# A change to a kernel

A Trainium2 kernel in raw Bass for eight cores. Each change is traced through the code before it is run; then its result is given, and at the end why.

## The inputs

From the reference program:

~~~python
D_MODEL = 1024
BATCH = 16
SEQ = 256
DEPTH = 1
DEC_BATCH = 8
DEC_SEQ = 1024
PAST_LEN = 512
GRID_W = 64
N_DIFF_HEADS = 6
DIFF_HEAD_DIM = 64
DIFF_V_DIM = 2 * DIFF_HEAD_DIM
N_FOURIER_HEADS = 4
FOURIER_HEAD_DIM = 64
D_FOURIER = N_FOURIER_HEADS * FOURIER_HEAD_DIM
D_ATTN = N_DIFF_HEADS * DIFF_V_DIM
D_MIX = D_FOURIER + D_ATTN
D_QK = N_DIFF_HEADS * 2 * DIFF_HEAD_DIM
D_IN = D_FOURIER + 2 * D_QK + D_ATTN
D_FF = 2816
CONV_W = 3
ROPE_THETA = 10000.0
EPS = 1e-6
Q_BLOCK = 128
def setup_inputs(seed: int = 0) -> dict:
    key = jax.random.key(seed)
    ks = jax.random.split(key, 26)
    f32 = jnp.float32
    def nrm(k, shape, s):
        return jax.random.normal(k, shape, f32) * s
    return {
        'x_prompt': nrm(ks[0], (BATCH, SEQ, D_MODEL), 1.0),
        'x_sample': nrm(ks[1], (DEC_BATCH, DEC_SEQ, D_MODEL), 1.0),
        'cache_k': nrm(ks[2], (DEC_BATCH, DEPTH, N_DIFF_HEADS, PAST_LEN, 2, DIFF_HEAD_DIM), 1.0),
        'cache_v': nrm(ks[3], (DEC_BATCH, DEPTH, N_DIFF_HEADS, PAST_LEN, DIFF_V_DIM), 1.0),
        'c': nrm(ks[4], (DEC_BATCH, D_MODEL), 1.0),
        'c_ctx': nrm(ks[5], (D_MODEL,), 1.0),
        'norm1_g': 1.0 + nrm(ks[6], (DEPTH, D_MODEL), 0.02),
        'norm2_g': 1.0 + nrm(ks[7], (DEPTH, D_MODEL), 0.02),
        'w_ada': nrm(ks[8], (DEPTH, D_MODEL, 6 * D_MODEL), 0.5 * D_MODEL ** -0.5),
        'b_ada': nrm(ks[9], (DEPTH, 6 * D_MODEL), 0.02),
        'w_in': nrm(ks[10], (DEPTH, D_MODEL, D_IN), D_MODEL ** -0.5),
        'q_norm_g': 1.0 + nrm(ks[11], (DEPTH, DIFF_HEAD_DIM), 0.02),
        'k_norm_g': 1.0 + nrm(ks[12], (DEPTH, DIFF_HEAD_DIM), 0.02),
        'lam_q1': nrm(ks[13], (DEPTH, DIFF_HEAD_DIM), 0.1),
        'lam_k1': nrm(ks[14], (DEPTH, DIFF_HEAD_DIM), 0.1),
        'lam_q2': nrm(ks[15], (DEPTH, DIFF_HEAD_DIM), 0.1),
        'lam_k2': nrm(ks[16], (DEPTH, DIFF_HEAD_DIM), 0.1),
        'subln_g': 1.0 + nrm(ks[17], (DEPTH, DIFF_V_DIM), 0.02),
        'w_out': nrm(ks[18], (DEPTH, D_MIX, D_MODEL), D_MIX ** -0.5),
        'w_gate': nrm(ks[19], (DEPTH, D_MODEL, D_FF), D_MODEL ** -0.5),
        'w_up': nrm(ks[20], (DEPTH, D_MODEL, D_FF), D_MODEL ** -0.5),
        'conv_w': nrm(ks[21], (DEPTH, CONV_W, D_FF), CONV_W ** -0.5),
        'conv_b': nrm(ks[22], (DEPTH, D_FF), 0.02),
        'w_down': nrm(ks[23], (DEPTH, D_FF, D_MODEL), D_FF ** -0.5),
    }
~~~

## The kernel

This version passes the check below. Parts that the changes do not touch are left out, as marked.

~~~python
import numpy as np
import ml_dtypes
import concourse.bass as bass
import concourse.mybir as mybir
from concourse.bass_utils import run_bass_kernel_spmd
from contextlib import ExitStack
F32 = mybir.dt.float32
BF16 = mybir.dt.bfloat16
AF = mybir.ActivationFunctionType
ALU = mybir.AluOpType
D = 1024
H = 6
DFF = 2816
NFC = DFF // 128
# ... lines 15 to 17 left out
NTOK = 1536
NV = 171
V_BADA, V_N1, V_N2, V_CS, V_CC, V_CW, V_CB, V_QG, V_KG, V_SG = 0, 48, 56, 64, 72, 80, 146, 168, 169, 170
def build_nc():
    nc = bass.Bass("TRN2", target_bir_lowering=False)
    def din(name, shape, dt=F32):
        return nc.dram_tensor(name, list(shape), dt, kind="ExternalInput").ap()
    def dout(name, shape, dt=F32):
        return nc.dram_tensor(name, list(shape), dt, kind="ExternalOutput").ap()
    xT = din("xT", [128, 3, 8, 512])
    ck = din("ck", [128, H, 512])
    cv = din("cv", [128, 4, 768])
# ... lines 30 to 33 left out
    w_out = din("w_out", [128, 8, D])
# ... lines 35 to 43 left out
    nkT = dout("nkT", [128, H, 512])
    nv = dout("nv", [2, H, 256, 128])
    es = ExitStack()
    with es:
        def sb(name, shape, dt=F32):
            return es.enter_context(nc.sbuf_tensor(name, list(shape), dt))
        def sem(name):
            return es.enter_context(nc.semaphore(name))
        ps_all = es.enter_context(nc.psum_tensor("ps_all", [128, 4096], F32))
        def bank(i, n=512, off=0):
# ... lines 54 to 60 stand in the diff
        sT = sb("sT", [128, 8, 2], BF16)
        lam_t = sb("lam_t", [128, 8])
        lamb = sb("lamb", [128, 256])
        epsc = sb("epsc", [128, 1])
        tmp16 = sb("tmp16", [128, 3, 16])
        dftc = sb("dftc", [128, 256], BF16)[:]
# ... lines 67 to 73 stand in the diff
            for s_ in shape[1:]:
                n *= s_
            if dt == F32:
                assert off + 4 * n <= ARENA_BYTES
                ap = arena[:, off // 4: off // 4 + n]
            else:
                assert off + 2 * n <= ARENA_BYTES
                ap = arena[:, off // 4: off // 4 + n // 2].bitcast(BF16)
            if len(shape) == 3:
                ap = ap.rearrange("p (a b) -> p a b", a=shape[1])
            elif len(shape) == 4:
                ap = ap.rearrange("p (a b c) -> p a b c", a=shape[1], b=shape[2])
            return ap
        x = [carve(b * 16384, [128, 8, 512]) for b in range(3)]
        hT = carve(49152, [128, 8, NTOK], BF16)
# ... lines 89 to 132 stand in the diff
        wu_r = [carve(R0 + 67584 + i * 4096 + 2048, [128, 8, 128], BF16) for i in range(NGU)]
        sq2 = [carve(R0 + 92160 + i * 1024, [128, 512], BF16) for i in range(3)]
        rstd2 = [carve(R0 + 95232 + i * 2048, [128, 512]) for i in range(2)]
        xn2 = [carve(R0 + 99328 + i * 2048, [128, 512]) for i in range(2)]
        t1f = [carve(R0 + 104448 + i * 6144, [128, NTOK]) for i in range(2)]
        wd_off = [116736, 122368, 67584 + 16896, 67584, 67584 + 5632, 67584 + 11264, 116736, 122368]
        wd = [carve(R0 + o_, [128, NFC, 128], BF16) for o_ in wd_off]
        neglam = lam_t[:, 5:6]
        sgs = lam_t[:, 6:7]
        d_vec, d_cbf, d_lamb = [sem("d_" + n) for n in ("vec", "cbf", "lamb")]
# ... lines 143 to 146 left out
        d_rope, d_dftc, d_dftp, d_dfts, d_vc, d_wout, d_ck = [
            sem("d_" + n) for n in ("rope", "dftc", "dftp", "dfts", "vc", "wout", "ck")]
# ... lines 149 to 157 left out
        ada_ev = sem("ada_ev")
# ... lines 159 to 180 left out
        v_eva = sem("v_eva")
        v_evd = sem("v_evd")
        v_cast = sem("v_cast")
        fu_mm = sem("fu_mm")
        fu_eva = sem("fu_eva")
        fu_evd = sem("fu_evd")
        f2_mm = sem("f2_mm")
        f2_eva = sem("f2_eva")
        f2_evd = sem("f2_evd")
# ... lines 190 to 205 stand in the diff
        sq2_ok = sem("sq2_ok")
        ss2_mm = sem("ss2_mm")
        ln2_ok = sem("ln2_ok")
# ... lines 209 to 223 left out
        for u, (m, b) in enumerate(order):
            units.append(("q", m, b, u))
            if (m, b) in ((5, 2), (7, 2), (9, 2), (11, 2)):
                units.append(("ada", 2 + (m - 5) // 2))
# ... lines 228 to 232 left out
        def rope_before(u):
            last = [x_ for x_ in range(6, u - 1) if order[x_][1] < 2 and x_ % 2 == u % 2]
            return rope_no(last[-1]) + 1 if last else 0
        def kp_no(u):
# ... lines 237 to 302 stand in the diff
            return (6 * f + i) % 8
        def taps(ap, a, e):
            return ap[:, 1024:1536].rearrange("p (s t) -> p s t", s=2)[:, :, a:e]
        def pe_program(h):
            def ada_part(j, slots, landed, done, bk):
                for qq in range(4):
                    h.wait_ge(landed[qq], done)
                    for c2 in range(2):
                        c = 2 * qq + c2
                        for k in range(8):
                            ins = h.matmul(bank(bk, 2, 2 * c), slots[qq][:, k, c2 * 128:(c2 + 1) * 128], sT[:, k, :], start=(k == 0), stop=(k == 7))
                    ins.then_inc(ada_mm, 1)
            def sumsq1(b):
                h.wait_ge(sq1_ok, 2 * b + 2)
                for k in range(8):
                    ins = h.matmul(bank(b), ones_bf, sq1[:, k, :], start=(k == 0), stop=(k == 7))
                ins.then_inc(ss1_mm, 1)
# ... lines 320 to 326 left out
            for t in range(NU + 4):
# ... lines 328 to 346 left out
                if step[0] == "q":
# ... lines 348 to 358 left out
                    for k in range(8):
                        ins = h.matmul(bank(u % 3), win_slots[g % 3][:, k, mc * 128:(mc + 1) * 128], hT[:, k, b * 512:(b + 1) * 512],
# ... lines 361 to 368 left out
            for i in range(12):
                B6, B7 = (6, 7) if i % 2 == 0 else (3, 4)
# ... lines 371 to 379 left out
                for k in range(8):
                    ins = h.matmul(bank(B7), hT[:, k, i * 128:(i + 1) * 128], win_slots[1][:, k, :], start=(k == 0), stop=(k == 7))
                ins.then_inc(v_mm, 1)
# ... lines 383 to 385 left out
            for i in range(12):
                if i == 3:
                    h.wait_ge(v_eva, 12)
                    h.wait_ge(v_evd, 12)
# ... lines 390 to 393 left out
                for fc in range(2):
                    ins = h.matmul(bank(i % 4, 256, fc * 256), xfT[:, fc, i * 128:(i + 1) * 128], dftc, start=True, stop=True)
                ins.then_inc(fu_mm, 1)
# ... lines 397 to 399 left out
            for n, (fc, tiles, table, ns, tok0, c0, ncol) in enumerate(f2):
# ... lines 401 to 407 left out
                for jl, j in enumerate(tiles):
                    for cs in range(2):
                        ins = h.matmul(bank(n % 4, ncol), u_tok[:, j, fc * 256 + cs * 128: fc * 256 + cs * 128 + 128],
# ... lines 411 to 488 stand in the diff
                b, m = j // 8, j % 8
                if j >= 4:
                    h.wait_ge(x1_ok, j - 3)
                for k in range(8):
                    ins = h.matmul(bank(j % 4), wout[:, k, m * 128:(m + 1) * 128], mixT[:, k, b * 512:(b + 1) * 512],
                                   start=(k == 0), stop=(k == 7))
                ins.then_inc(op_mm, 1)
# ... lines 496 to 499 left out
            def gate_block(f, b):
# ... lines 501 to 510 left out
                for k in range(8):
                    ins = h.matmul(bank(ffn_bank(f, b)), wg_r[f % NGU][:, k, :], hT[:, k, b * 512:(b + 1) * 512], start=(k == 0), stop=(k == 7))
                ins.then_inc(g_mm, 1)
            def up_block(f, b):
# ... lines 515 to 518 left out
                for k in range(8):
                    ins = h.matmul(bank(ffn_bank(f, 3 + b)), wu_r[f % NGU][:, k, :], hT[:, k, b * 512:(b + 1) * 512], start=(k == 0), stop=(k == 7))
# ... lines 521 to 533 left out
            for j in range(24):
# ... lines 535 to 540 left out
                for f in range(NFC):
# ... lines 542 to 545 left out
                    ins = h.matmul(bank(down_bank(j)), wd[d_][:, f, :], uT[:, f, b * 512:(b + 1) * 512], start=(f == 0), stop=(f == NFC - 1))
# ... lines 547 to 549 left out
        def act_program(h):
# ... lines 551 to 559 left out
            def h_odd(b):
# ... lines 561 to 565 left out
                for k in range(5, 8):
                    h.activation(out=hT[:, k, b * 512:(b + 1) * 512], in_=xn[b][:, k, :], func=AF.Identity,
                                 scale=G1[:, k, cnd:cnd + 1], bias=mods[:, 0, k, cnd:cnd + 1]).then_inc(h_a, 1)
# ... lines 569 to 579 left out
            for t in range(NU + 4):
                c_ = q_unit(t - 2)
                if c_ and c_[0] >= 2:
# ... lines 583 to 588 left out
                    h.activation(out=ln_r[r], in_=bank(3 + r), func=AF.Ln, bias=epsc[:]).then_inc(ln_ok, 1)
                    h.wait_ge(ln_ok, v + 1)
                    h.activation(out=ln_r[r], in_=ln_r[r], func=AF.Exp, scale=-0.5).then_inc(rs_ok, 1)
                s_ = q_unit(t - 1)
                if s_:
                    m, b, u = s_
                    h.wait_ge(pj_mm, u + 1)
                    if m < 2:
                        h.activation(out=xfT[:, m, b * 512:(b + 1) * 512], in_=bank(u % 3), func=AF.Copy).then_inc(xf_cp, 1)
                    else:
# ... lines 599 to 601 left out
                        h.activation(out=sq_r[u % 2], in_=bank(u % 3), func=AF.Square).then_inc(sq_ok, 1)
                if c_ and c_[0] >= 2:
                    m, b, u = c_
                    if b < 2:
# ... lines 606 to 608 left out
                        h.activation(out=qnb_r[u % 2], in_=qn_r[u % 2], func=AF.Copy).then_inc(cast_ok, 1)
                    elif m >= 8:
                        h.wait_ge(qn_ok, u - 5)
                        h.activation(out=kT_own[:, m - 8, 1024:1536], in_=kst_r[(m - 8) % 2], func=AF.Copy).then_inc(kc_ok, 1)
            for i in range(12):
# ... lines 614 to 620 stand in the diff
                        h.wait_ge(d_nv[i % 2], 16)
                    h.activation(out=vst_r[i % 2][:, 0:256], in_=bank(B6, 256), func=AF.Copy).then_inc(v_eva, 1)
            h.wait_ge(v_cast, 4)
            h.wait_ge(qk_ok, 24)
            for i in range(0, 12, 2):
                h.wait_ge(fu_mm, i + 1)
                h.activation(out=u_tok[:, i, :], in_=bank(i % 4), func=AF.Copy).then_inc(fu_eva, 1)
            for n, (fc, tiles, table, ns, tok0, c0, ncol) in enumerate(f2):
# ... lines 629 to 689 stand in the diff
                if b == 2:
                    h.wait_ge(xn2_ok, 8)
                h.activation(out=rstd2[b % 2], in_=bank(4 + b % 2), func=AF.Ln, scale=1.0 / D, bias=epsc[:]).then_inc(ln2_ok, 1)
                h.wait_ge(ln2_ok, b + 1)
                h.activation(out=rstd2[b % 2], in_=rstd2[b % 2], func=AF.Exp, scale=-0.5).then_inc(rs2_ok, 1)
            def h2_odd(b, k):
                cnd = 0 if b < 2 else 1
                h.wait_ge(xn2_ok, 8 * b + k + 1)
                h.activation(out=hT[:, k, b * 512:(b + 1) * 512], in_=xn2[k % 2], func=AF.Identity,
                             scale=G2[:, k, cnd:cnd + 1], bias=mods[:, 3, k, cnd:cnd + 1]).then_inc(h2_a, 1)
            for j in range(24):
# ... lines 701 to 704 left out
                h.activation(out=sq2[j % 3], in_=x[b][:, m, :], func=AF.Square).then_inc(sq2_ok, 1)
# ... lines 706 to 725 left out
        def dve_program(h):
# ... lines 727 to 776 left out
            for t in range(NU + 4):
                d = q_unit(t - 4)
                if d and d[0] >= 2 and d[1] < 2:
                    m, b, u = d
                    w = rope_no(u)
                    dst = qT if m < 8 else kT_own
                    hh = m - 2 if m < 8 else m - 8
# ... lines 784 to 786 left out
                    h.tensor_tensor(out=qn_r[r], in0=bank(5), in1=sinT[:, b * 512:(b + 1) * 512], op=ALU.mult).then_inc(t2_ok, 1)
                    h.wait_ge(t2_ok, w + 1)
                    h.tensor_tensor(out=dst[:, hh, b * 512:(b + 1) * 512], in0=t1_r[r], in1=qn_r[r], op=ALU.add).then_inc(qk_ok, 1)
                c_ = q_unit(t - 2)
                if c_ and c_[0] >= 2:
# ... lines 792 to 795 left out
                    if b == 2 and m < 8:
                        h.scalar_tensor_tensor(out=qT[:, m - 2, 1024:1536], in0=bank(u % 3), scalar=gcol, in1=ln_r[r], op0=ALU.mult, op1=ALU.mult).then_inc(qn_ok, 1)
                    elif b == 2:
# ... lines 799 to 801 left out
                        h.scalar_tensor_tensor(out=kst_r[m % 2], in0=bank(u % 3), scalar=gcol, in1=ln_r[r], op0=ALU.mult, op1=ALU.mult).then_inc(qn_ok, 1)
                    else:
                        w = rope_no(u)
                        if rope_before(u) > 0:
                            h.wait_ge(qk_ok, rope_before(u))
                        h.scalar_tensor_tensor(out=qn_r[r], in0=bank(u % 3), scalar=gcol, in1=ln_r[r], op0=ALU.mult, op1=ALU.mult).then_inc(qn_ok, 1)
                        h.wait_ge(qn_ok, u - 5)
# ... lines 809 to 819 stand in the diff
                        h.wait_ge(d_nv[i % 2], 16)
# ... lines 821 to 827 stand in the diff
                h.tensor_copy(out=u_tok[:, i, :], in_=bank(i % 4)).then_inc(fu_evd, 1)
            for n, (fc, tiles, table, ns, tok0, c0, ncol) in enumerate(f2):
# ... lines 830 to 879 stand in the diff
                h.wait_ge(rs2_ok, b + 1)
                if n >= 2 and k % 2 == 1:
                    h.wait_ge(h2_a, n // 2)
                if n >= 2 and k % 2 == 0:
                    h.wait_ge(h2_d, n // 2)
                h.tensor_tensor(out=xn2[k % 2], in0=x[b][:, k, :], in1=rstd2[b % 2], op=ALU.mult).then_inc(xn2_ok, 1)
                if k % 2 == 0:
                    h.wait_ge(xn2_ok, n + 1)
                    h.tensor_scalar(out=hT[:, k, b * 512:(b + 1) * 512], in0=xn2[0], scalar1=G2[:, k, cnd:cnd + 1],
                                    scalar2=mods[:, 3, k, cnd:cnd + 1], op0=ALU.mult, op1=ALU.add).then_inc(h2_d, 1)
            h.wait_ge(s_G, 2)
            for j in range(24):
# ... lines 892 to 894 left out
                h.scalar_tensor_tensor(out=x[b][:, m, :], in0=bank(j % 4), scalar=mods[:, 2, m, cnd:cnd + 1], in1=x[b][:, m, :],
                                       op0=ALU.mult, op1=ALU.add).then_inc(x1_ok, 1)
# ... lines 897 to 901 left out
            for f in range(NFC):
# ... lines 903 to 906 left out
                gs = ps_all[:, g0 * 512:g0 * 512 + 1024]
# ... lines 908 to 919 left out
            for j in range(24):
# ... lines 921 to 923 left out
                h.scalar_tensor_tensor(out=x[b][:, d_, :], in0=bank(down_bank(j)), scalar=mods[:, 5, d_, cnd:cnd + 1], in1=x[b][:, d_, :],
                                       op0=ALU.mult, op1=ALU.add).then_inc(y_ok, 1)
        def pool_program(h):
# ... lines 927 to 933 left out
            def load_win(g):
                if g >= 3:
                    h.wait_ge(pj_mm, last_unit(g - 3) + 1)
                h.dma_start(out=win_slots[g % 3], in_=w_in[g]).then_inc(d_win[g % 3], 16)
# ... lines 938 to 947 left out
            load_win(4)
            load_wa1(4)
            load_wa1(5)
# ... lines 951 to 957 stand in the diff
            h.wait_ge(v_cast, 4)
            h.wait_ge(d_nk[0], 48)
            h.wait_ge(d_nk[1], 48)
            h.wait_ge(kc_ok, 6)
            h.dma_start(out=wout, in_=w_out).then_inc(d_wout, 16)
            def load_gu(f):
                if f >= NGU:
# ... lines 965 to 971 stand in the diff
            for d_ in range(2):
                h.dma_start(out=wd[d_], in_=w_down[d_]).then_inc(d_wd[d_], 16)
            for f in range(NGU, NFC):
# ... lines 975 to 981 left out
        def sp_program(h):
            h.dma_start(out=vec[:], in_=vecT).then_inc(d_vec, 16)
            h.dma_start(out=cbf[:], in_=c_bf).then_inc(d_cbf, 16)
# ... lines 985 to 991 left out
            h.dma_start(out=ropeT, in_=c_rope).then_inc(d_rope, 16)
            h.dma_start(out=dftc, in_=c_dftc).then_inc(d_dftc, 16)
            h.dma_start(out=dftp, in_=c_dftp).then_inc(d_dftp, 16)
            for hh in range(H):
                h.wait_ge(qn_ok, kst_unit(hh) - 5)
                h.dma_start(out=nkT[:, hh, :], in_=kst_r[hh % 2]).then_inc(d_nk[hh % 2], 16)
            for ti in range(4):
                pi, tt = ti // 2, ti % 2
                h.wait_ge(v_eva, 9 + ti)
                h.wait_ge(v_evd, 9 + ti)
                h.dma_start(out=nv[pi, :, tt * 128:(tt + 1) * 128, :].rearrange("h s d -> s h d"),
                            in_=vst_r[ti % 2].rearrange("p (h d) -> p h d", d=128)).then_inc(d_nv[ti % 2], 16)
            h.wait_ge(v_mm, 12)
            h.wait_ge(qk_ok, 24)
            h.dma_start(out=dfts, in_=c_dfts).then_inc(d_dfts, 16)
# ... lines 1007 to 1015 left out
        def kst_unit(hh):
            return order.index((8 + hh, 2))
# ... lines 1018 to 1023 left out
def _consts():
    bf = ml_dtypes.bfloat16
    blk = np.zeros((128, 128), np.float32)
# ... lines 1027 to 1040 stand in the diff
    inv = 10000.0 ** (-np.arange(16) / 16.0)
    half = d // 32
    f = j % 16
# ... lines 1044 to 1048 left out
    rope = np.stack([cosT, sinT], 1).astype(np.float32)
# ... lines 1050 to 1052 left out
    for hh in range(2):
        C[hh * 64:(hh + 1) * 64, hh * 64:(hh + 1) * 64] = np.cos(a)
        Sn[hh * 64:(hh + 1) * 64, hh * 64:(hh + 1) * 64] = np.sin(a)
    dftc = np.concatenate([C, Sn], 1).astype(bf)
    def posdft(n):
# ... lines 1058 to 1061 left out
        return m.reshape(n // 128, 128, 2 * n).transpose(1, 0, 2).astype(bf)
    return dict(c_bf=cbf, c_rope=rope, c_dftc=dftc, c_dfts=posdft(1024), c_dftp=posdft(256))
_CACHE = {}
def _in_maps(inp):
    f = lambda a: np.ascontiguousarray(np.asarray(a, dtype=np.float32))
# ... lines 1067 to 1081 left out
    for i in range(NCORES):
        vt = np.zeros((128, NV), np.float32)
# ... lines 1084 to 1090 left out
        vt[:, V_QG] = np.tile(np.asarray(inp["q_norm_g"][0], np.float32), 2)
        vt[:, V_KG] = np.tile(np.asarray(inp["k_norm_g"][0], np.float32), 2)
# ... lines 1093 to 1114 left out
~~~

## The check

Each version is built for the chip and then run in the instruction-level simulator with its race detector on. The run must end, and the outputs must be finite and agree with the reference within bounds. A version can fail by a data race, a semaphore race, a deadlock, NaN or inf, wrong values, a read of memory that it has not written, or a refusal by the build. The simulator fills memory that was never written with NaN and refuses most reads of bytes that still belong to an earlier tile. The race detector takes semaphore waits and drains, with what follows from them, as order. Queue order serves between TensorE's matmuls and transposes, except in the row-tile case below; on another engine it does not order a compute instruction's write after an earlier compute instruction's read, whatever the distance. It also counts as data races, when nothing orders them, two engines on one PSUM bank and 32-partition quadrant, reads included; two matmuls from different row tiles of one tiling mode into one bank and quadrant; and two Pool instructions in which different Q7 cores both read or both write the same 16 partitions, the cores being counted from each operand's start partition. A wait on an engine's compute instruction covers its earlier compute instructions. Most reads of SBUF or PSUM bytes last written under another tensor's name are refused, padding included.

## Change 1, to the kernel above

~~~diff
--- before.py
+++ after.py
@@ -54,7 +54,7 @@
             return ps_all[:, i * 512 + off: i * 512 + off + n]
         vec = sb("vec", [128, NV])
         cbf = sb("cbf", [128, 4, 128], BF16)
-        blk64, ones_bf, mean128, perm = cbf[:, 0, :], cbf[:, 1, :], cbf[:, 2, :], cbf[:, 3, :]
+        blk64, ones_bf, ident, perm = cbf[:, 0, :], cbf[:, 1, :], cbf[:, 2, :], cbf[:, 3, :]
         mods = sb("mods", [128, 6, 8, 2])
         G1 = sb("G1", [128, 8, 2])
         G2 = sb("G2", [128, 8, 2])
@@ -67,7 +67,7 @@
         dftp = sb("dftp", [128, 2, 512], BF16)[:]
         lamjunk = sb("lamjunk", [128, 128])
         R0 = 73728
-        ARENA_BYTES = R0 + 129024
+        ARENA_BYTES = R0 + 129408
         arena = sb("arena", [128, ARENA_BYTES // 4])
         def carve(off, shape, dt=F32):
             n = 1
@@ -89,44 +89,48 @@
         mixT = hT
         wa0 = [carve(R0 + q * 4096, [128, 8, 256], BF16) for q in range(8)]
         sq1 = carve(R0 + 53248, [128, 8, 512], BF16)
-        xn = [carve(R0 + o_, [128, 8, 512]) for o_ in (36864, 86016, 102400)]
-        rstd1 = [carve(R0 + 118784 + b * 2048, [128, 512]) for b in range(3)]
+        xn = [carve(R0 + o_, [128, 8, 512]) for o_ in (36864, 86304, 102688)]
+        rstd1 = [carve(R0 + 119072 + b * 2048, [128, 512]) for b in range(3)]
         wa1 = [carve(R0 + q * 4096, [128, 8, 256], BF16) for q in range(4)]
-        V_own = carve(R0, [128, 12, 768], BF16)
-        qT = carve(R0 + 18432, [128, 6, NTOK], BF16)
-        kT_own = carve(R0 + 36864, [128, 6, NTOK], BF16)
-        xfT = carve(R0 + 55296, [128, 2, NTOK], BF16)
-        win_slots = [carve(R0 + 61440 + i * 8192, [128, 8, 512], BF16) for i in range(3)]
-        sq_r = [carve(R0 + 86016 + i * 1024, [128, 512], BF16) for i in range(2)]
-        qnb_r = [carve(R0 + 88064 + i * 1024, [128, 512], BF16) for i in range(2)]
-        ln_r = [carve(R0 + 90112 + i * 2048, [128, 512]) for i in range(2)]
-        qn_r = [carve(R0 + 94208 + i * 2048, [128, 512]) for i in range(2)]
-        t1_r = [carve(R0 + 98304 + i * 2048, [128, 512]) for i in range(2)]
-        ropeT = carve(R0 + 102400, [128, 2, 1024])
+        V_own = carve(R0, [128, 12, 6, 130], BF16)
+        qT = carve(R0 + 18720, [128, 6, NTOK], BF16)
+        kT_own = carve(R0 + 37152, [128, 6, NTOK], BF16)
+        xfT = carve(R0 + 55584, [128, 2, NTOK], BF16)
+        win_slots = [carve(R0 + 61728 + i * 8192, [128, 8, 512], BF16) for i in range(3)]
+        sq_r = [carve(R0 + 86304 + i * 1024, [128, 512], BF16) for i in range(2)]
+        qnb_r = [carve(R0 + 88352 + i * 1024, [128, 512], BF16) for i in range(2)]
+        ln_r = [carve(R0 + 90400 + i * 2048, [128, 512]) for i in range(2)]
+        qn_r = [carve(R0 + 94496 + i * 2048, [128, 512]) for i in range(2)]
+        t1_r = [carve(R0 + 98592 + i * 2048, [128, 512]) for i in range(2)]
+        ropeT = carve(R0 + 102688, [128, 2, 1024])
         cosT, sinT = ropeT[:, 0, :], ropeT[:, 1, :]
-        vst_r = [carve(R0 + 112640 + i * 3072, [128, 768]) for i in range(2)]
-        kst_r = [carve(R0 + 118784 + i * 2048, [128, 512]) for i in range(2)]
-        kT_cache = carve(R0 + 122880, [128, 6, 512], BF16)
-        V_cache = carve(R0 + 61440, [128, 4, 768], BF16)
-        dfts = carve(R0 + 67584, [128, 8, 2048], BF16)
-        u_tok = carve(R0 + 100352, [128, 12, 512], BF16)
-        E_r = [carve(R0 + 67584 + i * 2048, [128, 2, 512], BF16) for i in range(3)]
-        o3 = R0 + 73728
-        zcS = [carve(o3 + i * 2048, [128, 512]) for i in range(2)]; o3 += 4096
-        ocS = [carve(o3 + i * 2048, [128, 512]) for i in range(2)]; o3 += 4096
-        ofS = carve(o3, [128, 512]); o3 += 2048
-        osqS = carve(o3, [128, 512], BF16); o3 += 1024
-        olnS = carve(o3, [128, 512]); o3 += 2048
-        oP = o3
-        NPS = 3
-        zcP = [[carve(oP + (c * NPS + s_) * 1024, [128, 256]) for s_ in range(NPS)] for c in range(2)]; oP += 2 * NPS * 1024
-        ocP = [[carve(oP + (c * NPS + s_) * 1024, [128, 256]) for s_ in range(NPS)] for c in range(2)]; oP += 2 * NPS * 1024
-        ofP = [carve(oP + s_ * 1024, [128, 256]) for s_ in range(NPS)]; oP += NPS * 1024
-        oX = R0 + 55296
-        olnP = [carve(oX + s_ * 1024, [128, 256]) for s_ in range(NPS)]
-        osqP = [carve(oX + 3072 + s_ * 512, [128, 256], BF16) for s_ in range(NPS)]
-        wout = carve(R0 + 104448, [128, 8, D], BF16)
-        assert oP <= R0 + 104448
+        vst_r = [carve(R0 + 113024 + i * 3072, [128, 768]) for i in range(2)]
+        kst_r = [carve(R0 + 119168 + i * 2048, [128, 512]) for i in range(2)]
+        kT_cache = carve(R0 + 123264, [128, 6, 512], BF16)
+        V_cache = carve(R0 + 61728, [128, 4, 6, 130], BF16)
+        dfts = carve(R0 + 67968, [128, 8, 2048], BF16)
+        u_tok = carve(R0 + 100736, [128, 12, 512], BF16)
+        NE = 8
+        E_r = [carve(R0 + 67968 + i * 2048, [128, 2, 512], BF16) for i in range(NE)]
+        oS = R0 + 67968 + NE * 2048
+        OS = [carve(oS + i * 4128, [128, 8, 129]) for i in range(2)]
+        oS += 2 * 4128
+        w_r = [carve(oS + i * 2048, [128, 4, 128]) for i in range(2)]
+        oS += 2 * 2048
+        wsq = carve(oS, [128, 4, 128])
+        oS += 2048
+        on_r = [carve(oS + i * 1024, [128, 4, 128], BF16) for i in range(2)]
+        oS += 2 * 1024
+        rz = [carve(oS + i * 128, [128, 8]) for i in range(2)]
+        rho = [carve(oS + i * 128 + 32, [128, 4]) for i in range(2)]
+        rsq = [carve(oS + i * 128 + 48, [128, 4]) for i in range(2)]
+        ssq = [carve(oS + i * 128 + 64, [128, 4]) for i in range(2)]
+        vv = [carve(oS + i * 128 + 80, [128, 4]) for i in range(2)]
+        rs = [carve(oS + i * 128 + 96, [128, 4]) for i in range(2)]
+        tsc = [carve(oS + i * 128 + 112, [128, 4]) for i in range(2)]
+        oS += 256
+        assert oS <= R0 + 104736
+        wout = carve(R0 + 104736, [128, 8, D], BF16)
         uT = carve(R0, [128, NFC, NTOK], BF16)
         NGU = 6
         wg_r = [carve(R0 + 67584 + i * 4096, [128, 8, 128], BF16) for i in range(NGU)]
@@ -190,16 +194,21 @@
         qk_mm = sem("qk_mm")
         e_ok = sem("e_ok")
         av_mm = sem("av_mm")
-        ab_a = sem("ab_a")
-        ab_d = sem("ab_d")
-        fz = sem("fz")
-        fzl = sem("fzl")
-        fo = sem("fo")
-        f_of = sem("f_of")
+        s_ones = sem("s_ones")
+        o_mm = sem("o_mm")
+        o_ev = sem("o_ev")
+        f_rz = sem("f_rz")
+        f_rho = sem("f_rho")
+        f_rsq = sem("f_rsq")
+        f_w = sem("f_w")
         f_sq = sem("f_sq")
-        f_mm = sem("f_mm")
+        f_ss = sem("f_ss")
+        f_vv = sem("f_vv")
         f_ln = sem("f_ln")
         f_rs = sem("f_rs")
+        f_t = sem("f_t")
+        f_on = sem("f_on")
+        f_tr = sem("f_tr")
         f_ok = sem("f_ok")
         op_mm = sem("op_mm")
         x1_ok = sem("x1_ok")
@@ -237,66 +246,60 @@
             return sum(1 for x_ in range(6, u) if order[x_][1] == 2 and order[x_][0] >= 8)
         def last_unit(g):
             return max(u for u in range(42) if order[u][0] // 4 == g)
-        groups = [(hh, 1024 + 256 * p_, 256, p_) for p_ in range(2) for hh in range(H)] \
-            + [(hh, qb * 512, 512, None) for qb in range(2) for hh in range(H)]
+        groups = []
+        for hh in range(H):
+            groups.append(("s", hh, 0))
+            groups.append(("p", hh, 1024))
+        for hh in range(H):
+            groups.append(("s", hh, 512))
+        NG = len(groups)
         aun = []
-        for gi, (hh, q0, nq, p_) in enumerate(groups):
-            nt = 2 if nq == 256 else 12
+        for gi, (kind, hh, q0) in enumerate(groups):
+            nt = 12 if kind == "s" else 2
             for ti in range(nt):
                 aun.append((gi, ti, ti == 0, ti == nt - 1))
         NA = len(aun)
         pairs = [(0, 1), (2, 3)]
-        fin_at = [[] for _ in range(NA + 1)]
-        mean_bank = {}
-        pending = []
-        for u, (gi, ti, first, last) in enumerate(aun):
-            small = groups[gi][2] == 256
-            if last:
-                pending.append([3 if small else 5, "c1", gi])
-                pending.append([4 if small else 5, "c2", gi])
-            for ev in list(pending):
-                if ev not in pending:
-                    continue
-                if ev[0] > 0:
-                    ev[0] -= 1
-                    continue
-                pending.remove(ev)
-                if ev[1] == "c1":
-                    mean_bank[ev[2]] = (6 if gi % 2 == 0 else 4) if small else pairs[(u + 1) % 2][0]
-                fin_at[u].append((ev[1], ev[2]))
-                if not small and ev[1] == "c1":
-                    twin = [e2 for e2 in pending if e2[1] == "c2" and e2[2] == ev[2]][0]
-                    pending.remove(twin)
-                    fin_at[u].append(("c2", ev[2]))
-        for ev in pending:
-            if ev[1] == "c1":
-                mean_bank[ev[2]] = pairs[NA % 2][0]
-            fin_at[NA].append((ev[1], ev[2]))
-        def means_before(t, banks):
-            done = [x[1] for u in range(max(0, t - 2)) for x in fin_at[u] if x[0] == "c1" and mean_bank[x[1]] in banks]
-            return max(done) + 1 if done else 0
-        def fin_bufs(g):
-            if groups[g][2] == 256:
-                s_ = g % NPS
-                return zcP[0][s_], zcP[1][s_], ocP[0][s_], ocP[1][s_], ofP[s_], osqP[s_], olnP[s_]
-            return zcS[0], zcS[1], ocS[0], ocS[1], ofS, osqS, olnS
-        def oz_banks(g):
-            if groups[g][2] == 256:
-                bO, bZ = (4, 5) if g % 2 == 0 else (6, 7)
-                return bank(bO, 256, 0), bank(bO, 256, 256), bank(bZ, 256, 0), bank(bZ, 256, 256)
-            return bank(4), bank(5), bank(6), bank(7)
-        def k_tile(g, ti):
-            hh, q0, nq, p_ = groups[g]
-            j = 8 + 2 * p_ + ti if nq == 256 else ti
-            if nq == 512 and ti >= 8:
+        av_at = []
+        end_step = [0] * NG
+        u_next = 0
+        while u_next < NA:
+            t = len(av_at)
+            here = []
+            while u_next < NA and u_next <= t - 2 and len(here) < (2 if t - u_next > 2 else 1):
+                gi, ti, first, last = aun[u_next]
+                if first and gi > 0 and t < end_step[gi - 1] + 2:
+                    break
+                if last:
+                    end_step[gi] = t
+                here.append(u_next)
+                u_next += 1
+            assert u_next >= min(t, NA) - NE + 2
+            av_at.append(here)
+        NSTEP = len(av_at)
+        LN_AFTER, TR_AFTER = 5, 9
+        ln_at = [min(end_step[g] + LN_AFTER, NA - 1) for g in range(NG)]
+        tr_at = [end_step[g] + TR_AFTER for g in range(NG)]
+        fin_order = sorted([(end_step[g] + 0.5, "ev", g) for g in range(NG)]
+                           + [(end_step[g] + LN_AFTER + 1.5, "on", g) for g in range(NG)]
+                           + [(end_step[g] + TR_AFTER + 0.5, "mix", g) for g in range(NG)])
+        def k_tile(g, ti, p_):
+            kind, hh, q0 = groups[g]
+            if kind == "p":
+                return kT_own[:, hh, 1024 + 256 * p_ + ti * 128: 1024 + 256 * p_ + (ti + 1) * 128]
+            if ti >= 8:
                 return kT_cache[:, hh, (ti - 8) * 128:(ti - 7) * 128]
-            return kT_own[:, hh, j * 128:(j + 1) * 128]
-        def v_tile(g, ti):
-            hh, q0, nq, p_ = groups[g]
-            j = 8 + 2 * p_ + ti if nq == 256 else ti
-            if nq == 512 and ti >= 8:
-                return V_cache[:, ti - 8, hh * 128:(hh + 1) * 128]
-            return V_own[:, j, hh * 128:(hh + 1) * 128]
+            return kT_own[:, hh, ti * 128:(ti + 1) * 128]
+        def v_tile(g, ti, qb):
+            kind, hh, q0 = groups[g]
+            if kind == "p":
+                return V_own[:, 8 + 2 * (qb // 2) + ti, hh, 0:129]
+            if ti >= 8:
+                return V_cache[:, ti - 8, hh, 0:129]
+            return V_own[:, ti, hh, 0:129]
+        def o_region(r):
+            o0 = (4 + r // 3) * 512 + (r % 3) * 129
+            return ps_all[:, o0:o0 + 129]
         f2 = [(fc, [8 + 2 * p_, 9 + 2 * p_], dftp, 256, 1024 + 256 * p_, 0, 256) for p_ in range(2) for fc in range(2)] \
             + [(fc, list(range(8)), dfts, 1024, 0, c0, 512) for fc in range(2) for c0 in (0, 512)]
         def ffn_bank(f, i):
@@ -411,78 +414,62 @@
                                        table[:, jl, cs * ns + c0: cs * ns + c0 + ncol], start=(idx == 0), stop=(idx == 2 * len(tiles) - 1))
                         idx += 1
                 ins.then_inc(f2_mm, 1)
-            def mean_of(g, u):
-                nq = groups[g][2]
-                h.wait_ge(f_sq, g + 1)
-                if mean_bank[g] < 4:
-                    h.wait_ge(e_ok, min(u + 2, NA))
-                else:
-                    h.wait_ge(ab_d, aun[u][0])
-                    if g > 0:
-                        h.wait_ge(f_ln, g)
-                h.matmul(bank(mean_bank[g], nq), mean128, fin_bufs(g)[5], start=True, stop=True).then_inc(f_mm, 1)
+            def transposes(g):
+                h.wait_ge(f_on, g + 1)
+                if g > 0:
+                    h.wait_ge(f_ok, g)
+                for qb in range(4):
+                    ins = h.matmul(bank(7, 128, qb * 128), on_r[g % 2][:, qb, :], ident, start=True, stop=True)
+                ins.then_inc(f_tr, 1)
+            def scores(t):
+                g, ti, first, last = aun[t]
+                kind, hh, q0 = groups[g]
+                pr = pairs[t % 2]
+                if t >= 2:
+                    h.wait_ge(e_ok, t - 1)
+                halves = [(0, 0, 512)] if kind == "s" else [(0, 0, 256), (1, 256, 256)]
+                for p_, c0, n in halves:
+                    kt = k_tile(g, ti, p_)
+                    q = qT[:, hh, q0 + c0:q0 + c0 + n]
+                    h.matmul(bank(pr[0], n, c0), kt[0:64, :], q[0:64, :], start=True, stop=True)
+                    ins = h.matmul(bank(pr[1], n, c0), kt[64:128, :], q[64:128, :], start=True, stop=True)
+                ins.then_inc(qk_mm, 1)
+            def weighted_values(u):
+                g, ti, first, last = aun[u]
+                E = E_r[u % NE]
+                h.wait_ge(e_ok, u + 1)
+                for r in range(8):
+                    if first and g > 0 and r % 3 == 0:
+                        h.wait_ge(o_ev, 3 * (g - 1) + r // 3 + 1)
+                    qb = r % 4
+                    ins = h.matmul(o_region(r), E[:, r // 4, qb * 128:(qb + 1) * 128], v_tile(g, ti, qb),
+                                   start=first and r % 3 == 0, stop=last, skip_group_check=True)
+                    if last and r in (2, 5):
+                        ins.then_inc(o_mm, 1)
+                ins.then_inc(av_mm, 1)
             h.wait_ge(qk_ok, 24)
             h.wait_ge(kc_ok, 6)
             h.wait_ge(d_ck, 16)
             h.wait_ge(f2_eva, 4)
             h.wait_ge(f2_evd, 4)
             h.wait_ge(v_cast, 4)
-            for t in range(NA + 2):
+            h.wait_ge(s_ones, 2)
+            h.wait_ge(d_vc, 16)
+            for t in range(max(NSTEP, tr_at[-1] + 1)):
                 if t < NA:
-                    g, ti, first, last = aun[t]
-                    hh, q0, nq, p_ = groups[g]
-                    pr = pairs[t % 2]
-                    if t >= 2:
-                        h.wait_ge(e_ok, t - 1)
-                    fm = means_before(t, pr)
-                    if fm > 0:
-                        h.wait_ge(f_ln, fm)
-                    kt = k_tile(g, ti)
-                    h.matmul(bank(pr[0], nq), kt[0:64, :], qT[0:64, hh, q0:q0 + nq], start=True, stop=True)
-                    h.matmul(bank(pr[1], nq), kt[64:128, :], qT[64:128, hh, q0:q0 + nq], start=True, stop=True).then_inc(qk_mm, 1)
-                u = t - 2
-                if u < 0:
-                    continue
-                g, ti, first, last = aun[u]
-                hh, q0, nq, p_ = groups[g]
-                if u == 0:
-                    h.wait_ge(d_vc, 16)
-                h.wait_ge(e_ok, u + 1)
-                if first and nq == 256 and g >= 2:
-                    h.wait_ge(ab_d, g - 1)
-                    fm = means_before(u + 2, (4, 6))
-                    if fm > 0:
-                        h.wait_ge(f_ln, fm)
-                if first and nq == 512:
-                    h.wait_ge(ab_d, g)
-                    h.wait_ge(ab_a, g)
-                    fm = means_before(u + 2, (4, 6))
-                    h.wait_ge(f_ln, fm)
-                E = E_r[u % 3]
-                vt = v_tile(g, ti)
-                if nq == 256:
-                    bO, bZ = (4, 5) if g % 2 == 0 else (6, 7)
-                    Ef = E.rearrange("p c n -> p (c n)")[:, 0:512]
-                    h.matmul(bank(bO), vt, Ef, start=first, stop=last)
-                    h.matmul(bank(bZ), ones_bf, Ef, start=first, stop=last).then_inc(av_mm, 1)
-                else:
-                    h.matmul(bank(4), vt, E[:, 0, :], start=first, stop=last)
-                    h.matmul(bank(5), vt, E[:, 1, :], start=first, stop=last)
-                    h.matmul(bank(6), ones_bf, E[:, 0, :], start=first, stop=last)
-                    h.matmul(bank(7), ones_bf, E[:, 1, :], start=first, stop=last).then_inc(av_mm, 1)
-                for what, g2 in fin_at[u]:
-                    if what == "c1":
-                        mean_of(g2, u)
-            for what, g2 in fin_at[NA]:
-                if what == "c1":
-                    mean_of(g2, NA - 1)
+                    scores(t)
+                if t < NSTEP:
+                    for u in av_at[t]:
+                        weighted_values(u)
+                for g in range(NG):
+                    if tr_at[g] == t:
+                        transposes(g)
             def sumsq2(j):
                 h.wait_ge(sq2_ok, j + 1)
                 if j % 8 == 0 and j >= 16:
                     h.wait_ge(ln2_ok, j // 8 - 1)
                 h.matmul(bank(4 + (j // 8) % 2), ones_bf, sq2[j % 3], start=(j % 8 == 0), stop=(j % 8 == 7)).then_inc(ss2_mm, 1)
-            h.wait_ge(f_ok, 24)
-            h.wait_ge(f_ln, 24)
+            h.wait_ge(f_ok, NG)
             h.wait_ge(e_ok, NA)
             h.wait_ge(d_wout, 16)
             for j in range(24):
@@ -614,7 +601,7 @@
                 B6 = 6 if i % 2 == 0 else 3
                 h.wait_ge(v_mm, i + 1)
                 if i < 8:
-                    h.activation(out=V_own[:, i, 0:256], in_=bank(B6, 256), func=AF.Copy).then_inc(v_eva, 1)
+                    h.activation(out=V_own[:, i, 0:2, 0:128], in_=bank(B6, 256).rearrange("p (h d) -> p h d", d=128), func=AF.Copy).then_inc(v_eva, 1)
                 else:
                     if i >= 10:
                         h.wait_ge(v_cast, i - 9)
@@ -629,61 +616,20 @@
                 if n % 2 == 1:
                     h.wait_ge(f2_mm, n + 1)
                     h.activation(out=mixT[:, fc, tok0 + c0: tok0 + c0 + ncol], in_=bank(n % 4, ncol), func=AF.Copy).then_inc(f2_eva, 1)
-            def fin(what, g):
-                nq = groups[g][2]
-                Z0, Z1, O0, O1, OF, OSQ, OLN = fin_bufs(g)
-                if what == "c1":
-                    h.wait_ge(f_of, g + 1)
-                    h.activation(out=OSQ, in_=OF, func=AF.Square).then_inc(f_sq, 1)
-                else:
-                    h.wait_ge(f_mm, g + 1)
-                    h.activation(out=OLN, in_=bank(mean_bank[g], nq), func=AF.Ln, bias=epsc[:]).then_inc(f_ln, 1)
-                    h.wait_ge(f_ln, g + 1)
-                    h.activation(out=OLN, in_=OLN, func=AF.Exp, scale=-0.5).then_inc(f_rs, 1)
-            for t in range(NA + 2):
-                b_ = t - 1
-                if 0 <= b_ < NA:
-                    g, ti, first, last = aun[b_]
-                    nq = groups[g][2]
-                    pr = pairs[b_ % 2]
-                    E = E_r[b_ % 3]
-                    h.wait_ge(qk_mm, b_ + 1)
-                    if b_ >= 3:
-                        h.wait_ge(av_mm, b_ - 2)
-                    Eo = E if nq == 512 else E.rearrange("p c n -> p (c n)")[:, 0:512].rearrange("p (c n) -> p c n", c=2)
-                    h.activation(out=Eo, in_=ps_all[:, pr[0] * 512: pr[0] * 512 + 1024].rearrange("p (c n) -> p c n", c=2)[:, :, 0:nq],
-                                 func=AF.Exp, scale=0.125).then_inc(e_ok, 1)
-                u = t - 2
-                if u < 0:
-                    continue
-                g, ti, first, last = aun[u]
-                nq = groups[g][2]
-                if last:
-                    Z0, Z1, O0, O1, OF, OSQ, OLN = fin_bufs(g)
-                    bO0, bO1, bZ0, bZ1 = oz_banks(g)
-                    h.wait_ge(av_mm, u + 1)
-                    if nq == 256:
-                        if g == 0:
-                            h.wait_ge(f2_mm, 8)
-                        if g >= NPS:
-                            h.wait_ge(f_of, g - NPS + 1)
-                        h.activation(out=Z0, in_=bZ0, func=AF.Ln).then_inc(fzl, 1)
-                        h.activation(out=Z1, in_=bZ1, func=AF.Ln).then_inc(ab_a, 1)
-                        h.wait_ge(fzl, g + 1)
-                        h.activation(out=Z0, in_=Z0, func=AF.Exp, scale=-1.0).then_inc(fz, 1)
-                        h.wait_ge(ab_a, g + 1)
-                        h.activation(out=Z1, in_=Z1, func=AF.Exp, scale=-1.0).then_inc(fz, 1)
-                    else:
-                        if g >= 13:
-                            h.wait_ge(f_of, g)
-                        h.activation(out=Z1, in_=bZ1, func=AF.Ln).then_inc(fzl, 1)
-                        h.activation(out=O0, in_=bO0, func=AF.Copy).then_inc(ab_a, 1)
-                        h.wait_ge(fzl, g + 1)
-                        h.activation(out=Z1, in_=Z1, func=AF.Exp, scale=-1.0).then_inc(fz, 1)
-                for what, g2 in fin_at[u]:
-                    fin(what, g2)
-            for what, g2 in fin_at[NA]:
-                fin(what, g2)
+            for t in range(NA):
+                E = E_r[t % NE]
+                pr = pairs[t % 2]
+                h.wait_ge(qk_mm, t + 1)
+                if t >= NE:
+                    h.wait_ge(av_mm, t - NE + 1)
+                h.activation(out=E.rearrange("p c n -> p (c n)"), in_=ps_all[:, pr[0] * 512: pr[0] * 512 + 1024],
+                             func=AF.Exp, scale=0.125).then_inc(e_ok, 1)
+                for g in range(NG):
+                    if ln_at[g] == t:
+                        h.wait_ge(f_vv, g + 1)
+                        h.activation(out=rs[g % 2], in_=vv[g % 2], func=AF.Ln, scale=1.0 / 128, bias=epsc[:]).then_inc(f_ln, 1)
+                        h.wait_ge(f_ln, g + 1)
+                        h.activation(out=rs[g % 2], in_=rs[g % 2], func=AF.Exp, scale=-0.5).then_inc(f_rs, 1)
             def norm2(b):
                 cnd = 0 if b < 2 else 1
                 h.wait_ge(ss2_mm, 8 * b + 8)
@@ -809,11 +755,13 @@
                         h.tensor_tensor(out=t1_r[r], in0=qn_r[r], in1=cosT[:, b * 512:(b + 1) * 512], op=ALU.mult).then_inc(t1_ok, 1)
                 if t < NU and units[t][0] == "ada":
                     ada_mods(units[t][1], units[t][1])
+            h.wait_ge(ada_ev, 6)
+            h.memset(V_own[:, :, :, 128:129], 1.0).then_inc(s_ones, 1)
             for i in range(12):
                 B7 = 7 if i % 2 == 0 else 4
                 h.wait_ge(v_mm, i + 1)
                 if i < 8:
-                    h.tensor_copy(out=V_own[:, i, 256:768], in_=bank(B7)).then_inc(v_evd, 1)
+                    h.tensor_copy(out=V_own[:, i, 2:6, 0:128], in_=bank(B7).rearrange("p (h d) -> p h d", d=128)).then_inc(v_evd, 1)
                 else:
                     vst = vst_r[i % 2]
                     if i >= 10:
@@ -821,7 +769,8 @@
                     h.tensor_copy(out=vst[:, 256:768], in_=bank(B7)).then_inc(v_evd, 1)
                     h.wait_ge(v_evd, i + 1)
                     h.wait_ge(v_eva, i + 1)
-                    h.tensor_copy(out=V_own[:, i, :], in_=vst).then_inc(v_cast, 1)
+                    h.tensor_copy(out=V_own[:, i, :, 0:128], in_=vst.rearrange("p (h d) -> p h d", d=128)).then_inc(v_cast, 1)
+            h.memset(V_cache[:, :, :, 128:129], 1.0).then_inc(s_ones, 1)
             scale_of(G2, 4, V_N2, 6)
             for i in range(1, 12, 2):
                 h.wait_ge(fu_mm, i + 1)
@@ -830,50 +779,51 @@
                 if n % 2 == 0:
                     h.wait_ge(f2_mm, n + 1)
                     h.tensor_copy(out=mixT[:, fc, tok0 + c0: tok0 + c0 + ncol], in_=bank(n % 4, ncol)).then_inc(f2_evd, 1)
-            def fin2(g):
-                hh, q0, nq, p_ = groups[g]
-                OF, OSQ, OLN = fin_bufs(g)[4:]
+            def evict_and_norm(g):
+                s_ = g % 2
+                u_last = max(u for u in range(NA) if aun[u][0] == g)
+                o = OS[s_]
+                of = o.rearrange("p r d -> p (r d)")
+                h.wait_ge(o_mm, 2 * g + 1)
+                h.tensor_copy(out=of[:, 0:387], in_=bank(4, 387)).then_inc(o_ev, 1)
+                h.wait_ge(o_mm, 2 * g + 2)
+                h.tensor_copy(out=of[:, 387:774], in_=bank(5, 387)).then_inc(o_ev, 1)
+                h.wait_ge(av_mm, u_last + 1)
+                h.tensor_copy(out=of[:, 774:1032], in_=bank(6, 258)).then_inc(o_ev, 1)
+                h.wait_ge(o_ev, 3 * g + 3)
+                h.reciprocal(out=rz[s_].unsqueeze(2), in_=o[:, :, 128:129]).then_inc(f_rz, 1)
+                h.wait_ge(f_rz, g + 1)
+                h.scalar_tensor_tensor(out=rho[s_].unsqueeze(2), in0=o[:, 0:4, 128:129], scalar=neglam, in1=rz[s_][:, 4:8].unsqueeze(2),
+                                       op0=ALU.mult, op1=ALU.mult).then_inc(f_rho, 1)
+                h.tensor_tensor(out=rsq[s_], in0=rz[s_][:, 0:4], in1=rz[s_][:, 0:4], op=ALU.mult).then_inc(f_rsq, 1)
+                h.wait_ge(f_rho, g + 1)
+                for qb in range(4):
+                    h.scalar_tensor_tensor(out=w_r[s_][:, qb, :], in0=o[:, 4 + qb, 0:128], scalar=rho[s_][:, qb:qb + 1], in1=o[:, qb, 0:128],
+                                           op0=ALU.mult, op1=ALU.add).then_inc(f_w, 1)
+                h.wait_ge(f_w, 4 * g + 4)
+                h.tensor_tensor(out=wsq, in0=w_r[s_], in1=w_r[s_], op=ALU.mult).then_inc(f_sq, 1)
+                h.wait_ge(f_sq, g + 1)
+                h.tensor_reduce(out=ssq[s_], in_=wsq, axis=mybir.AxisListType.X, op=ALU.add).then_inc(f_ss, 1)
+                h.wait_ge(f_ss, g + 1)
+                h.wait_ge(f_rsq, g + 1)
+                h.tensor_tensor(out=vv[s_], in0=ssq[s_], in1=rsq[s_], op=ALU.mult).then_inc(f_vv, 1)
+            def scaled(g):
+                s_ = g % 2
                 h.wait_ge(f_rs, g + 1)
-                h.scalar_tensor_tensor(out=mixT[:, 2 + hh, q0:q0 + nq], in0=OF, scalar=sgs, in1=OLN, op0=ALU.mult, op1=ALU.mult).then_inc(f_ok, 1)
-            def own(n):
-                h.wait_ge(fo, n)
-            n_fo = 0
-            n_fz = 0
-            for u in range(NA):
-                g, ti, first, last = aun[u]
-                nq = groups[g][2]
-                if last:
-                    Z0, Z1, O0, O1, OF, OSQ, OLN = fin_bufs(g)
-                    bO0, bO1, bZ0, bZ1 = oz_banks(g)
-                    h.wait_ge(av_mm, u + 1)
-                    if nq == 256:
-                        h.wait_ge(fz, n_fz + 1)
-                        h.tensor_tensor(out=O0, in0=bO0, in1=Z0, op=ALU.mult)
-                        h.wait_ge(fz, n_fz + 2)
-                        h.tensor_tensor(out=O1, in0=bO1, in1=Z1, op=ALU.mult).then_inc(ab_d, 1)
-                        n_fz += 2
-                        h.wait_ge(ab_d, g + 1)
-                    else:
-                        h.tensor_copy(out=Z0, in_=bZ0).then_inc(fo, 1)
-                        h.tensor_copy(out=O1, in_=bO1).then_inc(ab_d, 1)
-                        own(n_fo + 1)
-                        h.reciprocal(out=Z0, in_=Z0).then_inc(fo, 1)
-                        own(n_fo + 2)
-                        h.wait_ge(ab_a, g + 1)
-                        h.tensor_tensor(out=O0, in0=O0, in1=Z0, op=ALU.mult).then_inc(fo, 1)
-                        h.wait_ge(fz, n_fz + 1)
-                        h.wait_ge(ab_d, g + 1)
-                        h.tensor_tensor(out=O1, in0=O1, in1=Z1, op=ALU.mult).then_inc(fo, 1)
-                        n_fz += 1
-                        n_fo += 4
-                        own(n_fo)
-                    h.scalar_tensor_tensor(out=OF, in0=O1, scalar=neglam, in1=O0, op0=ALU.mult, op1=ALU.add).then_inc(f_of, 1)
-                for what, g2 in fin_at[u]:
-                    if what == "c2":
-                        fin2(g2)
-            for what, g2 in fin_at[NA]:
-                if what == "c2":
-                    fin2(g2)
+                h.tensor_tensor(out=tsc[s_], in0=rs[s_], in1=rz[s_][:, 0:4], op=ALU.mult).then_inc(f_t, 1)
+                h.wait_ge(f_t, g + 1)
+                h.tensor_tensor(out=on_r[s_], in0=w_r[s_], in1=tsc[s_].unsqueeze(2).to_broadcast([128, 4, 128]), op=ALU.mult).then_inc(f_on, 1)
+            def to_mix(g):
+                kind, hh, q0 = groups[g]
+                h.wait_ge(f_tr, g + 1)
+                h.tensor_scalar(out=mixT[:, 2 + hh, q0:q0 + 512], in0=bank(7), scalar1=sgs, scalar2=None, op0=ALU.mult).then_inc(f_ok, 1)
+            for key, what, g in fin_order:
+                if what == "ev":
+                    evict_and_norm(g)
+                elif what == "on":
+                    scaled(g)
+                else:
+                    to_mix(g)
             def norm2_chunk(b, k):
                 cnd = 0 if b < 2 else 1
                 n = 8 * b + k
@@ -951,7 +901,7 @@
             h.wait_ge(h_d, 15)
             h.dma_start(out=kT_cache, in_=ck).then_inc(d_ck, 16)
             h.wait_ge(v_mm, 12)
-            h.dma_start(out=V_cache, in_=cv).then_inc(d_vc, 16)
+            h.dma_start(out=V_cache[:, :, :, 0:128], in_=cv.rearrange("p a (h d) -> p a h d", d=128)).then_inc(d_vc, 16)
             h.wait_ge(f2_mm, 8)
             h.wait_ge(d_nv[0], 32)
             h.wait_ge(d_nv[1], 32)
@@ -965,7 +915,7 @@
                     h.wait_ge(u_mm, 3 * (f - NGU) + 3)
                 h.dma_start(out=wg_r[f % NGU], in_=w_gate[f]).then_inc(d_gu[f % NGU], 16)
                 h.dma_start(out=wu_r[f % NGU], in_=w_up[f]).then_inc(d_gu[f % NGU], 16)
-            h.wait_ge(f_ok, 24)
+            h.wait_ge(f_ok, NG)
             for f in range(NGU):
                 load_gu(f)
             h.wait_ge(op_mm, 24)
@@ -1027,14 +977,14 @@
     blk[:64, :64] = 1.0 / 64
     blk[64:, 64:] = 1.0 / 64
     ones = np.ones((128, 128), np.float32)
-    mean = np.full((128, 128), 1.0 / 128, np.float32)
+    ident = np.eye(128, dtype=np.float32)
     p = np.arange(128)
     d = p % 64
     j = d % 32
     partner = p - j + (j + 16) % 32
     perm = np.zeros((128, 128), np.float32)
     perm[partner, p] = 1.0
-    cbf = np.stack([blk, ones, mean, perm], 1).astype(bf)
+    cbf = np.stack([blk, ones, ident, perm], 1).astype(bf)
     t = np.arange(1024)
     row = (t // 64).astype(np.float64)
     col = (t % 64).astype(np.float64)
~~~

### Trace

1. Hunks in order.
- `mean128` becomes `ident` in `cbf`. The arena grows by 384 bytes.
- The carve map moves mostly by 288 or 384 bytes. V tiles become `[.., 6, 130]`. The old finish buffers give way to 8 E slots, `OS`, `w_r`, `wsq`, `on_r` and small vectors.
- Semaphores are replaced. Groups, `av_at`, `ln_at`, `tr_at` and `fin_order` are new.
- PE: scores go to banks 0-3, weighted values to banks 4-6, transposes to bank 7.
- ACT: strided V copies, a flat Exp, and a small Ln/Exp per group.
- DVE: two memsets of ones, new V copies, `evict_and_norm`, `scaled`, `to_mix`.
- Pool: strided V_cache load, and a wait on `NG`. Constants: the identity.

2. Space. The arena is 73728+129408 = 203136 bytes. The other printed tensors are 684+1024+384+64+64+32+32+1024+4+192+512+2048+512 = 6576. The total is 209712, against about 212992 usable by the Trainium skill's SBUF page. It fits. The assert holds too: 67968+16384+8256+4096+2048+2048+256 = 101056, below 104736.

3. Early carve overlaps, relative to R0. V_own is 0-18720, qT ends at 37152, kT_own at 55584, xfT at 61728, win_slots at 86304, where xn[1] starts. sq1 ends at 61440, so the early window loads miss it. Does qT's new overlap with xn[0] (36864-37152) race? Those bytes belong to head 5, columns 1464 on, written by DVE for m=7, b=2. That follows the projections, which need the hT made from xn[0]. The waits inside the projection loop are partly left out, but kT_own's writes over xn[0] rest on the same data chain. vst_r[1] crosses rstd1[0] by 96 bytes and kst_r[1] crosses rstd1[2] by 96; both are written after the norms are consumed.

4. Late overlaps. V_cache is 61728-67968, dfts 67968-100736, u_tok 100736-113024, vst 113024-119168, kst to 123264, kT_cache to 129408. E_r and `OS` overlay dfts; on_r[1] and the small vectors reach into u_tok. ACT's first Exp waits `qk_mm`, which covers PE's earlier f2 matmuls. DVE's first write waits `o_mm`, also after them. wout (104736-121120) is loaded after `f2_mm` 8, `v_cast` 4 and the `d_nv` and `d_nk` waits. The gate/up slots (67584-92160) wait `f_ok` 18.

5. Who writes the ones? `memset(V_own[:, :, :, 128:129], 1.0)` overlays wa1 (0-16384). It follows `h.wait_ge(ada_ev, 6)`; six ada parts 0-5 exist, and their evictions follow the PE reads. The eviction body is left out, but `scale_of(G2, 4, V_N2, 6)` uses the same total. The V_cache memset follows DVE's `v_mm` 12, hence every PE read of win slot 0. ACT, DVE and DMA writes touch columns 0:128 only. PE waits `s_ones` 2, `d_vc` 16, `v_cast` 4, and V evictions at i=3. Column 129 is never read, since every v tile is `0:129`.

6. Schedule by hand. NG = 18, NA = 12·12+6·2 = 156. Unit 0 is taken at t=2, unit 11 at t=13, so end_step[0]=13. At t=14 unit 12 breaks (14<15); at 15 unit 12 goes, at 16 unit 13, end_step[1]=16. At 18 units 14 and 15 go. Then u runs at t=u+3: unit 25 at 28, units 26 and 27 at 30, then 28 and 29 at 32. Ends continue 42, 44, 56, 58, 70, 72, 84, 86, 98, 110, 122, 134, 146, 158. `t - u_next` never passes about 4, so the assert (at most 6) holds. The PE loop runs 168 steps, the last transposes at 167.

7. Deadlock over E? Exp t waits `av_mm` t-7, meaning units up to t-8. Scores t waits Exp t-2, which needs only units up to t-10; PE has issued units to at least t-8 by then. Closed.

8. Deadlock over the finish? DVE order for ends E and E+2 is ev E+0.5, ev E+2.5, on E+6.5, on E+8.5, mix E+9.5, mix E+11.5, next ev E+14.5. ACT's Ln at E+5 needs scores up to E+5 and DVE's `f_vv`; PE waits on `f_on` only at E+9, with those scores issued. PE waits `o_ev` no earlier than E+2, and DVE then needs only PE work of earlier steps. Last group: `ln_at` clamps to 155, after Exp 155 has fed all remaining values; PE reaches 158 without further Exps. `f_ok` 18 follows.

9. PSUM accumulation. Regions r start at bank 4+r//3, column (r%3)·129, at most 387 columns. `start=first and r % 3 == 0` fires once per bank per group, for r=0, 3, 6. The Trainium skill's PSUM page says `first_mm` clears bits over the whole bank, and later groups in disjoint columns then overwrite. So r=1, 2 overwrite on the first unit and add afterwards. No second start reaches the bank in the group. Correct.

10. Bank sharing. DVE reads bank 4 after `o_mm` 2g+1, bank 5 after 2g+2, bank 6 after `av_mm`. PE re-enters each bank after `o_ev` 3(g-1)+1, +2, +3. Bank 7 is guarded by `f_ok` g and `f_tr` g+1. Scores use row tile 0 in pr[0] and row tile 64 in pr[1], so row tiles never share a bank, also for the four prompt matmuls. The start by banks 0-3 follows `f2_eva`/`f2_evd`; banks 4-7 were evicted under `v_eva`, `v_evd`, `qk_ok`.

11. DVE and ACT buffer reuse, s_=g%2.
- OS and rho: readers done by `f_w` 4g+4. wsq: `f_ss`.
- rz: last read by tsc, `f_t` awaited. rsq, ssq and vv: DVE's `f_rs` wait follows ACT's `f_vv`.
- w_r and tsc: last read by on_r's write; PE waits `f_on`, DVE waits `f_tr` in mix(g). Is mix(g) before ev(g+2)? Keys 22.5 against 28.5 and 25.5 against 30.5 at the start, 95.5 against 110.5 later: yes.
- rs: ACT rewrites after `f_vv` g+3, signalled after DVE's `f_t` g+1 wait. on_r: `f_tr`.
Each read after write inside ev has its wait: `o_ev`, `f_rz`, `f_rho`, `f_w`, `f_rsq`, `f_sq`, `f_ss`. All counters have one incrementing engine.

12. Values. Column 128 gives Z. w = O0 + neglam·(Z0/Z1)·O1, so w/Z0 is the wanted difference. vv = Σw²/Z0², and Ln with scale 1/128 plus eps gives the mean; tsc = rs/Z0. The identity matmul makes on.T, [d, q], so `sgs` per partition fits and columns match q0 to q0+512. Prompt qb 0, 1 take V tiles 8+ti and qb 2, 3 take 10+ti, matching the two score halves. bf16 rounding of on_r is modest.

13. Legality. Each VectorE operation has at most one PSUM input; the others read SBUF from partition 0. Matmul outputs are fp32 within a bank, both operands bf16. The casting V_cache DMA stays on Pool, as the skill's DMA page requires; its non-partition destination steps stay in the row. The builder's treatment of `skip_group_check` is not printed.

14. Weighing. No step found a fault. The riskiest access is PE's overwrite of banks 4-6 for the next group while DVE empties them, closed by `h.wait_ge(o_ev, 3 * (g - 1) + r // 3 + 1)`. What remains is unseen code around the shifted carves and builder acceptance of the new calls. The forecast is a pass.

Verdict before the run: it passes the check (chance of passing: 83 in 100).

### Result

The version passed the check. It also gave the right result on a Trainium2 chip.

## Why change 1 passed

A near version failed with a data race:

~~~text
RaceCondition: Single-core race (core 0)
WRITE(arena) without proper synchronization with prior op READ(arena) that updates d_nv0 to 32, but this WRITE only waited on d_nv0 >= 16. The prior op is SDMA packets on HWDGE queue of SP (qSPDynamicHW) engines 0,1,2,3,4,5,6,7,8,9,10,11,12,13,14,15 (#17 on engine 0).
Prior Instruction I-75 :  SP DMACopy out=[dt.float32@nv_set+196608:[[128, 128], [32768, 6], [1, 128]]] in=[dt.float32@arena_set+46664:[[50760, 128], [128, 6], [1, 128]]] queue=qSPDynamicHW mode=Copy oob_is_err=True cce_op=AluOpType.bypass single_packet=False ant_dge_precooked=True  update:S[d_nv0]+=16
[cut]
~~~

From that version to this one:

~~~diff
--- before.py
+++ after.py
@@ -68,5 +68,5 @@
         lamjunk = sb("lamjunk", [128, 128])
         R0 = 73728
-        ARENA_BYTES = R0 + 129312
+        ARENA_BYTES = R0 + 129408
         arena = sb("arena", [128, ARENA_BYTES // 4])
         def carve(off, shape, dt=F32):
@@ -105,7 +105,7 @@
         ropeT = carve(R0 + 102688, [128, 2, 1024])
         cosT, sinT = ropeT[:, 0, :], ropeT[:, 1, :]
-        vst_r = [carve(R0 + 112928 + i * 3072, [128, 768]) for i in range(2)]
-        kst_r = [carve(R0 + 119072 + i * 2048, [128, 512]) for i in range(2)]
-        kT_cache = carve(R0 + 123168, [128, 6, 512], BF16)
+        vst_r = [carve(R0 + 113024 + i * 3072, [128, 768]) for i in range(2)]
+        kst_r = [carve(R0 + 119168 + i * 2048, [128, 512]) for i in range(2)]
+        kT_cache = carve(R0 + 123264, [128, 6, 512], BF16)
         V_cache = carve(R0 + 61728, [128, 4, 6, 130], BF16)
         dfts = carve(R0 + 67968, [128, 8, 2048], BF16)
~~~

Change 1 moves `u_tok` to `R0 + 100736`. It takes 12·512·2 = 12288 bytes, so it ends at 113024. `vst_r` now starts at `R0 + 113024`, exactly at that end, and this line keeps the version right.

In the near version `vst_r` began at 112928. The message's source offset confirms it: 46664·4 = 186656 = 73728 + 112928. Row 11 of `u_tok` covers 112000 to 113024, so its last 96 bytes lay in `vst_r[0]`.

The named DMA writes the `nv` offset 196608 = 6·256·128, so it is `ti` = 2 and reads `vst_r[0]`, raising `d_nv0` to 32. The racing write is likely DVE's `h.tensor_copy(out=u_tok[:, i, :], in_=bank(i % 4))` at i = 11. DVE's printed wait `h.wait_ge(d_nv[i % 2], 16)` covers only the first DMA from that slot. Pool's `h.wait_ge(d_nv[0], 32)` guards `wout`, not `u_tok`.

The deciding rule comes from the message: an engine's compute write over bytes that a DMA reads must be ordered behind that DMA's completion, by waits or drains and what follows from them, and here 16 is not 32. The Trainium skill's DMA page likewise makes the full increment the ordering. In the passing version the buffers share no byte, so no such wait is needed. The near version on a chip: not run.

The trace in hindsight. The forecast was right. Step 4 holds the deciding numbers, "u_tok 100736-113024, vst 113024-119168", but draws nothing from the zero gap. Step 14 names the bank reuse under `o_ev` as riskiest; that guard is real but is not what broke the near version.

Step 3 is false in "columns 1464 on": head 5 of `qT` starts at 34080, and (36864 − 34080)/2 = 1392. The b = 2 conclusion stands.

The end steps, the 168 PE steps, the E waits and the 209712 bytes recount correctly. Steps 3 and 5 rested partly on left-out lines, and step 13 left `skip_group_check` open. The build and simulator settle that acceptance; the correct chip result shows no harm in that run.

To carry over. When a repacked arena moves a buffer against one that a DMA still reads, compute both byte ranges to the end. If they share any byte, look for a wait on that DMA's last count before the write.
